# A change to a kernel

A Trainium2 kernel in Tile. Each change is traced through the code before it is run; then its result is given, and at the end why.

## The inputs

From the reference program:

~~~python
D_MODEL = 2048
BATCH = 1
SEQ = 256
DEPTH = 1
N_BRANCH = 4
BRANCH_W = 512
ML_HEADS = 4
ML_DQK = 64
ML_DV = 128
ML_CHUNK = 128
ML_CONV = 3
ATT_WINDOW = (128, 512, 2048)
ATT_DIL = (1, 4, 16)
ATT_NGROUP = 3
ATT_HEADS = 8
ATT_DH = 64
ATT_W = ATT_NGROUP * ATT_HEADS * ATT_DH
SG_CHUNK = 128
SG_GROUPS = 4
SG_DG = BRANCH_W // SG_GROUPS
POOL_WINDOWS = (2, 4, 8, 16)
POOL_DG = BRANCH_W // len(POOL_WINDOWS)
N_EGROUPS = 4
EXP_PER_GROUP = 8
N_EXPERTS = N_EGROUPS * EXP_PER_GROUP
TOP_K = 2
D_EXPERT = 512
MOE_BLOCK = 128
ALPHA = (2.0 * DEPTH) ** 0.25
BETA = (8.0 * DEPTH) ** -0.25
LN_EPS = 1e-5
NEG = -1e30
IN_SIZES = (ML_HEADS * ML_DQK, ML_HEADS * ML_DQK, ML_HEADS * ML_DV, ML_HEADS * ML_DV, 2 * 2 * ML_HEADS,
            ATT_W, ATT_W, ATT_W, BRANCH_W, BRANCH_W, BRANCH_W)
D_IN = sum(IN_SIZES)
IN_SPLITS = tuple(int(c) for c in np.cumsum(IN_SIZES)[:-1])
kernel_name = "hybrid_bidir_mlstm_dilattn_sgmlp_pool_hmoe"
_first_inputs = setup_inputs
~~~

The reference program's inputs, by name, type and shape:

~~~text
x: float32 [1, 256, 2048]
w_in: float32 [1, 2048, 7696]
ml_conv_w: float32 [1, 3, 512]
ml_gate_b: float32 [1, 2, 2, 4]
ml_norm_w: float32 [1, 512]
sg_ln_g: float32 [1, 512]
sg_ln_b: float32 [1, 512]
sg_w: float32 [1, 4, 128, 128]
sg_b: float32 [1, 4, 128]
pool_w: float32 [1, 4, 128, 128]
pool_scale: float32 [1, 512]
w_gate: float32 [1, 2048, 8192]
b_gate: float32 [1, 8192]
w_branch: float32 [1, 4, 512, 2048]
w_out: float32 [1, 2048, 2048]
ln1_g: float32 [1, 2048]
ln1_b: float32 [1, 2048]
w_router_group: float32 [1, 2048, 4]
b_router_group: float32 [1, 4]
w_router_expert: float32 [1, 2048, 32]
b_router_expert: float32 [1, 32]
w_exp_gate: float32 [1, 32, 2048, 512]
w_exp_up: float32 [1, 32, 2048, 512]
w_exp_down: float32 [1, 32, 512, 2048]
ln2_g: float32 [1, 2048]
ln2_b: float32 [1, 2048]
~~~

## The kernel

This version passes the check below. Parts that the changes do not touch are left out, as marked.

~~~python
from contextlib import ExitStack
from itertools import count
import concourse.bass as bass
import concourse.tile as tile
from concourse import mybir
from concourse.bass import ds
from concourse.masks import make_identity
from concourse._compat import with_exitstack
F32 = mybir.dt.float32
F32R = mybir.dt.float32r
I32 = mybir.dt.int32
BF = mybir.dt.bfloat16
AF = mybir.ActivationFunctionType
OP = mybir.AluOpType
AX = mybir.AxisListType.X
PSUM = bass.MemoryType.PSUM
P = 128
T = 256
D = 2048
KT = D // P
NB = 4
NE = 32
CAP = 64
DE = 512
ALPHA = 2.0 ** 0.25
EPS = 1e-5
NEG = -1e30
MQ, MV, MO, AQ, AK, AV, SU, SV, PP = 0, 512, 1024, 1552, 3088, 4624, 6160, 6672, 7184
KC = 2
RAWN, SPLN = 6, 3
IN_ORDER = [MQ, MV, MO, SU, SV, PP] + [c + 512 * g for c in (AV, AK, AQ) for g in range(3)]
MIXERS = 0, 2, 3, 1
RINGS, LATE, RESIDUAL = (5, 8, 3, 1, 1), 8, 3
TURN = (0, 5), (1, 8), (2, 3), (3, 1), (4, 1)
LAST = (0, 512), (512, 512), (1024, 512), (1536, 256), (1792, 256)
EARLY = 25, 40, 3
AHEAD = (0, 6, 12), (0, 6, 12), (0, 8), ()
START = 40
@with_exitstack
def kernel_body(ctx: ExitStack, tc: tile.TileContext, a, out):
    nc = tc.nc
    V, S, G, PE = nc.vector, nc.scalar, nc.gpsimd, nc.tensor
    def pool(name, bufs=1, **kw):
        return ctx.enter_context(tc.tile_pool(name=name, bufs=bufs, **kw))
    loads_in_order = ExitStack()
    loads_in_order.enter_context(tc.manual_schedule(engines={mybir.EngineType.SP}))
    glob = pool("glob")
# ... lines 48 to 50 left out
    splp = dense.enter_context(tc.tile_pool(name="splp", bufs=SPLN))
    rawp = dense.enter_context(tc.tile_pool(name="rawp", bufs=RAWN))
    bigm = dense.enter_context(tc.tile_pool(name="bigm", bufs=1))
    big = bigx.enter_context(tc.tile_pool(name="big", bufs=1))
    pacc = pool("pacc", 2, space=PSUM)
    psm = pool("psm", 4, space=PSUM)
    def big_tile(tag, dt, name):
        return big.tile([P, 4096], dt, tag=tag, name=name)
    def mid_tile(tag, dt, name):
        return bigm.tile([P, 12 * T if tag[-1] == "a" else 4 * T + 8], dt, tag=tag, name=name)
    def sm(name):
        return psm.tile([P, 512], F32, tag="sm", name=name)
    def acc2(name):
        return pacc.tile([P, 1024], F32, tag="acc", name=name)
    bg = []
    def tick():
        while bg:
            try:
                next(bg[0])
                return
            except StopIteration:
                bg.pop(0)
    def drain():
        while bg:
            tick()
    zeros = splp.tile([P, P], mybir.dt.bfloat16, tag="lo", name="zeros")
# ... lines 77 to 81 left out
    xl = big_tile("b2", F32R, "xl").rearrange("p (k t) -> p k t", k=KT)
    def split(hi, lo, src):
        S.activation(hi, src, AF.Copy)
        V.tensor_tensor(lo, src, hi.bitcast(F32), op=OP.subtract)
    def load_x(k0, n):
        r = rawp.tile([P, n, T], F32, tag="raw", name="xraw")
        nc.sync.dma_start(r, a["xT"].rearrange("(p k) t -> p k t", p=P)[:, k0:k0 + n])
        split(xh[:, k0:k0 + n], xl[:, k0:k0 + n], r)
    def load_split(view, k0, c0, xload=False):
        w = 512
        r = rawp.tile([P, KC, w], F32, tag="raw", name="wraw")
        h = splp.tile([P, KC, w], F32R, tag="hi", name="whi")
        l = splp.tile([P, KC, w], F32R, tag="lo", name="wlo")
# ... lines 95 to 100 left out
        if xload and k0 == KT - 2 * KC:
            started.append(G.tensor_copy(glob.tile([1, 1], F32, name="mark"), r[0:1, 0, 0:1]).ins)
# ... lines 103 to 121 left out
    def side_load(dst, src):
        with tc.issue_after(started[0]):
            nc.gpsimd.dma_start(dst, src)
    def next_block():
        while len(ready) < SPLN - 1:
            spec = next(blocks, None)
            if spec is None:
                break
            ready.append(load_split(*spec))
        return ready.pop(0)
    def dense_T(nk, rh, rl):
        ps = acc2("ps_t")
        for k0 in range(0, nk, KC):
# ... lines 135 to 144 left out
        return ps
    def dense_N(nk, rh, rl, between=None, halves=False):
        ps = [acc2("ps_n")]
        if halves:
# ... lines 149 to 174 left out
    ident = glob.tile([P, P], F32, name="ident")
    epsc = glob.tile([P, 1], F32, name="epsc")
    cols = glob.tile([P, 116], F32, name="cols")
# ... lines 178 to 181 left out
    wr = glob.tile([P, KT, 36], F32, tag="wr", name="wr")
    wrs = glob.tile([P, 2, 36], F32, name="wrs")
    g1k = glob.tile([P, KT], F32, name="g1k")
    b1k = glob.tile([P, KT], F32, name="b1k")
    rbias = glob.tile([1, 36], F32, name="rbias")
    def constants():
# ... lines 188 to 190 left out
        rows = rawp.tile([116, P], F32, tag="raw", name="rows")
# ... lines 192 to 201 left out
    def router_constants():
# ... lines 203 to 210 left out
        ones = rawp.tile([P, P], F32, tag="raw", name="ones")
        G.memset(ones, 1.0)
        wtmp = rawp.tile([P, KT, 36], F32, tag="raw", name="wtmp")
# ... lines 214 to 226 left out
    vap = pool_x.enter_context(tc.tile_pool(name="vap", bufs=1, side="right"))
    va = vap.tile([P, 3, 2, 512], F32, name="va")
    mixx = ExitStack()
    mix = mixx.enter_context(tc.tile_pool(name="mix", bufs=1, side="right"))
# ... lines 231 to 238 left out
    def conv_silu():
        for m in range(4):
            V.tensor_scalar(qk[:, m], qkp[:, m, 0:256], convw[:, m:m + 1], None, op0=OP.mult)
            for j in (1, 2):
                V.scalar_tensor_tensor(qk[:, m], qkp[:, m, j:j + 256], convw[:, 4 * j + m:4 * j + m + 1], qk[:, m],
                                       op0=OP.mult, op1=OP.add)
            yield
        S.activation(m5[:, 1032:2056], m5[:, 1032:2056], AF.Silu)
        V.tensor_scalar(m5[:, 1032:1544], m5[:, 1032:1544], 0.125, None, op0=OP.mult)
    NR = 64
    rt_ = lambda n: mix.tile([NR, T], F32, tag=n, name=n)
    gs = mix.tile([16, T], F32, name="gs")
    wgr = mix.tile([P, KT, 16], F32, name="wgr")
    wgs = mix.tile([P, KT, 48], F32R, name="wgs")
# ... lines 253 to 259 left out
        pg = sm("ps_gates")
# ... lines 261 to 267 left out
    acol = mix.tile([P, 2, NR], F32, name="acol")
    fcol = mix.tile([P, 2, NR], F32, name="fcol")
    def mlstm():
        zi, zf = rt_("zi"), rt_("zf")
        gb = mix.tile([NR, 2], F32, name="gb")
# ... lines 273 to 284 left out
        S.activation(e, e, AF.Exp, scale=-1.0)
        V.tensor_scalar(w, e, 1.0, None, op0=OP.add)
        yield
        S.activation(y, w, AF.Ln)
        V.tensor_scalar(w, w, 1.0, None, op0=OP.subtract)
        V.tensor_scalar(den, w, 0.0, None, op0=OP.is_equal)
        V.tensor_tensor(w, w, den, op=OP.add)
        yield
        V.tensor_tensor(y, y, den, op=OP.add)
        V.reciprocal(w, w)
        V.tensor_tensor(y, y, w, op=OP.mult)
        V.tensor_tensor(y, y, e, op=OP.mult)
        yield
        lf = den
        V.scalar_tensor_tensor(lf, zf, 0.0, y, op0=OP.min, op1=OP.subtract)
# ... lines 300 to 304 left out
        on = rt_("e")
        G.memset(on, 1.0)
        bc = rt_("w")
        V.tensor_tensor_scan(bc, on, fl2, 0.0, op0=OP.mult, op1=OP.add)
        aa = zi2
        V.tensor_tensor(aa, zi2, bc, op=OP.subtract)
        yield
        mm = rt_("y")
        V.tensor_tensor_scan(mm, aa, aa, 0.0, op0=OP.max, op1=OP.max)
        flr = rt_("fl2")
        V.tensor_tensor(flr, bc, mm, op=OP.add)
        S.activation(flr, flr, AF.Exp, scale=-1.0)
# ... lines 317 to 322 left out
        nm2 = mix.tile([P, T], F32R, name="nm2")
        twohot = mix.tile([P, NR], F32R, name="twohot")
# ... lines 325 to 333 left out
        stat = mix.tile([P, 8, 6], F32, name="stat")
        mv = mix.tile([P, 8, 2], F32, name="mv")
        sT, pT = {}, {}
        def weights(h, d):
            if d == 0:
# ... lines 339 to 343 left out
                sT[h] = mix.tile([P, 2, T], F32, tag="sT", name="sT", bufs=2)
# ... lines 345 to 348 left out
            for s in range(2):
                lo, hi = (s * P, T) if d == 0 else (0, (s + 1) * P)
                e1 = mix.tile([P, T], F32, tag="e1", name="e1", bufs=4)
# ... lines 352 to 359 left out
        def values(h, d):
# ... lines 361 to 368 left out
            for t in range(2):
                o = psn[:, t * 129:(t + 1) * 129]
                dn = mix.tile([P, 1], F32, tag="dn", name="dn", bufs=4)
# ... lines 372 to 389 left out
        rstd = mix.tile([P, 8], F32, name="rstd")
# ... lines 391 to 397 left out
        for h in range(4):
# ... lines 399 to 402 left out
            yt = mix.tile([P, T], F32, tag="yt", name="yt", bufs=2)
            V.scalar_tensor_tensor(yt, pt[:, :T], mlnw[:, h:h + 1], so[:, h], op0=OP.mult, op1=OP.mult)
            split(yh[:, 0, h], yl[:, 0, h], yt)
    sgw = mix.tile([P, 4, P], F32, name="sgw")
    sgr = {n: mix.tile([P, 512], F32, name=n) for n in ("sg_ln_g", "sg_ln_b", "sg_b")}
    def sg_constants():
        side_load(sgw, a["sg_wT"])
        for n, dst in sgr.items():
            r = rawp.tile([1, 512], F32, tag="raw", name="sgrow")
            side_load(r, a[n].rearrange("(o c) -> o c", o=1))
            G.partition_broadcast(dst, r)
            yield
    def spatial_gating():
        sstat = mix.tile([P, 2, 6], F32, name="sstat")
        smv = mix.tile([P, 2, 2], F32, name="smv")
        srs = mix.tile([P, 2], F32, name="srs")
# ... lines 419 to 429 left out
        for g in range(4):
# ... lines 431 to 433 left out
            yt = mix.tile([P, T], F32, tag="yt", name="yt", bufs=2)
# ... lines 435 to 439 left out
    pw = mix.tile([P, 4, P], F32, name="pw")
    pp = mix.tile([P, 4, 272], F32, name="pp")
    def pooling():
        ti = mix.tile([P, T], F32, name="ti")
        with tc.issue_after(started[0]):
            G.iota(ti, pattern=[[1, T]], base=0, channel_multiplier=0, allow_small_or_imprecise_dtypes=True)
        for g in range(4):
            h = 1 << g
            cnt = mix.tile([P, T], F32, tag="cnt", name="cnt")
            ct = mix.tile([P, T], F32, tag="ct", name="ct")
# ... lines 450 to 455 left out
            while w < 2 * h:
                n -= w
                nx = mix.tile([P, 272], F32, tag="win", name="win", bufs=2)
# ... lines 459 to 461 left out
            dd = mix.tile([P, T], F32, tag="ct", name="dd")
# ... lines 463 to 467 left out
            yt = mix.tile([P, T], F32, tag="yt", name="yt", bufs=2)
# ... lines 469 to 497 left out
    def v_rows(g, vT):
        for s in range(2):
            pt = sm("pt_v")
            for m in range(4):
                PE.transpose(pt[:, m * P:(m + 1) * P], vT[:, m, s * P:(s + 1) * P], ident)
            S.activation(va[:, g, s], pt, AF.Copy)
            yield
    for g in range(3):
        ps = dense_T(KT, xh, xl)
        vT = rawp.tile([P, 4, T], F32, tag="raw", name="vT")
# ... lines 508 to 513 left out
    att = attx.enter_context(tc.tile_pool(name="att", bufs=1, side="right", reuse_waits="tile"))
    jrow = att.tile([P, T], F32, name="jrow")
    nd = att.tile([P, 2, 512], F32, name="nd")
    icol = att.tile([P, 2], F32, name="icol")
    def distances():
# ... lines 519 to 527 left out
        for s in range(2):
            dist = att.tile([P, T], F32, tag="yta", name="dist", bufs=2)
# ... lines 530 to 534 left out
            dint = att.tile([P, P], I32, tag="dint", name="dint", bufs=2)
            V.tensor_copy(dint, dist[:, s * P:(s + 1) * P])
            for g, msk in ((1, 3), (2, 15)):
                o = nd[:, s, T + P * (g - 1):T + P * g]
                dm = att.tile([P, P], I32, tag="dint", name="dm", bufs=2)
                V.tensor_scalar(dm, dint, msk, None, op0=OP.bitwise_and)
                dmf = att.tile([P, P], F32, tag="sc", name="dmf", bufs=2)
# ... lines 542 to 548 left out
    qa, ka = (bigm.tile([P, 12, T], F32, tag=tag, name=nm) for tag, nm in (("m5a", "qa"), ("m6a", "ka")))
    q2 = [bigm.tile([P, 3, T], F32R, tag=tag, name="q2") for tag in ("m5b", "m6b")]
    k2 = att.tile([P, 2, 3, 2, T], F32R, name="k2")
# ... lines 552 to 561 left out
    def attention():
        sc, pT = {}, {}
        def parts(hp):
            S.activation(q2[0], qa[:, hp:12:4], AF.Copy)
            G.tensor_tensor(q2[1], qa[:, hp:12:4], q2[0].bitcast(F32), op=OP.subtract)
            for j in range(2):
                pr = slice(64 * j, 64 * j + 64)
                S.activation(k2[pr, 0, :, j], ka[pr, hp:12:4], AF.Copy)
                G.tensor_tensor(k2[pr, 1, :, j], ka[pr, hp:12:4], k2[pr, 0, :, j].bitcast(F32), op=OP.subtract)
        def scores(hp, s):
# ... lines 572 to 581 left out
            for j in range(2):
                slope = 2.0 ** (-(2 * hp + j + 1) / 3.0)
                t = att.tile([P, 512], F32, tag="sc", name="sc", bufs=2)
# ... lines 585 to 588 left out
                st = att.tile([P, 4], F32, tag="st", name="st", bufs=4)
# ... lines 590 to 594 left out
        def turn(hp, s, j):
            if s == 0:
                pT[hp, j] = att.tile([P, 2, 512], F32, tag="pT", name="pT", bufs=3)
            ptp = sm("pt_p")
            for b in range(4):
                PE.transpose(ptp[:, b * P:(b + 1) * P], sc[hp, s, j][:, b * P:(b + 1) * P], ident)
            S.activation(pT[hp, j][:, s], ptp, AF.Copy)
        def outputs(hp):
# ... lines 603 to 613 left out
            yt = att.tile([P, T], F32, tag="yta", name="yta", bufs=2)
# ... lines 615 to 632 left out
    rings, x1p, xk_p, ys_p, xe_p, hs_p, ex_p = [], [], [], [], [], [], []
    w1v = a["w_exp_gate"].rearrange("e (p k) f -> e p (k f)", p=P)
    w3v = a["w_exp_up"].rearrange("e (p k) f -> e p (k f)", p=P)
    w2v = a["w_exp_down"].rearrange("e (p k) c -> e p k c", p=P)
# ... lines 637 to 650 left out
    loads = list(expert_loads())
    loaded = {}
    used = [0]
    def places():
        turn = [i for i in TURN for i in [i[0]] * i[1]]
        slot = lambda i: rings[i].tile([P, 2048], F32, tag="er", name="er")
        for i in turn:
            yield slot(i)
        yield ys_p[0].tile([P, 2048], F32, tag="ys", name="er_ys")
        for s in range(2):
            yield x1p[0].tile([P, D], F32, tag=f"x1{s}", name="er_x1")
        while True:
            for i in turn:
                yield slot(i)
    place = places()
    issued = count()
    def prefetch():
        i, t = next(issued), next(place)
        src = loads[i]
        nc.sync.dma_start(t if len(src.shape) == 2 else t[:, :src.shape[1] * src.shape[2]].rearrange("p (k c) -> p k c", k=src.shape[1]), src)
        loaded[i] = t
    def eload():
        while used[0] not in loaded:
            prefetch()
        used[0] += 1
        return loaded.pop(used[0] - 1)
    def early():
        for i in range(EARLY[1]):
            if i >= EARLY[0] and (i - EARLY[0]) % EARLY[2] == 0:
                prefetch()
            yield
    def quarters(t):
        return [t[:, q * 4 * T:(q + 1) * 4 * T].rearrange("p (k t) -> p k t", k=4) for q in range(t.shape[1] // (4 * T))]
    bg.append(attention())
    gat = att
    for db in range(4):
        mer = gat.tile([P, 4 * T], F32, tag="mer", name="mer")
        for i, n in enumerate(MIXERS):
            ps = dense_T(KT, xh, xl)
            sig = gat.tile([P, 4 * T], F32, tag="sig", name="sig")
# ... lines 691 to 705 left out
        if db == 0:
            attx.close()
            pool_x.close()
            rings.append(pool("ring_e", RINGS[0], side="right", reuse_waits="tile"))
            gatx = ExitStack()
            gat = gatx.enter_context(tc.tile_pool(name="gat", bufs=1, side="right", reuse_waits="tile"))
# ... lines 712 to 715 left out
    bigx.close()
    x1p.append(pool("x1p", side="right", reuse_waits="tile"))
    rings.append(pool("ring_a", RINGS[1], side="right", reuse_waits="tile"))
    x1 = [x1p[0].tile([P, D], F32, tag=f"x1{s}", name="x1") for s in range(2)]
    def bcast_row(dst, src, row):
        nc.gpsimd.dma_start(row, src.rearrange("(o c) -> o c", o=1))
        G.partition_broadcast(dst, row)
    stat = glob.tile([P, 2, 5, 6], F32, name="lstat")
    def ln_stats(s):
        mv = glob.tile([P, 2], F32, tag="lmv", name="lmv", bufs=2)
        rs = glob.tile([P, 2], F32, tag="lrs", name="lrs", bufs=2)
        V.bn_aggr(mv, stat[:, s, 0:4])
        S.activation(rs[:, 0:1], mv[:, 1:2], AF.Sqrt, bias=epsc)
        V.reciprocal(rs[:, 0:1], rs[:, 0:1])
        V.scalar_tensor_tensor(rs[:, 1:2], mv[:, 0:1], -1.0, rs[:, 0:1], op0=OP.mult, op1=OP.mult)
        return mv, rs
    wrp = ExitStack()
    wrt = wrp.enter_context(tc.tile_pool(name="wrt", bufs=1))
    wr2 = wrt.tile([P, 12, 72], F32R, name="wr2")
    split(wr2[:, :, 0:36], wr2[:, :, 36:72], wr[:, 0:12])
    stack = glob.tile([72, 36], F32, name="stack")
    V.tensor_tensor(stack, ident[0:72, 0:36], ident[0:72, 36:72], op=OP.add)
    pl, pl2 = sm("ps_lg"), sm("ps_lg2")
    last = [None]
    def router_products(c):
        yield
        for j in range(0, 4, 2):
# ... lines 743 to 747 left out
            xt = rawp.tile([P, 2, 2, T], F32R, tag="raw", name="x1T")
# ... lines 749 to 755 left out
        if c == 2:
            S.activation(glob.tile([P, 1], F32, tag="warm", name="warm"), stat[:, 0, 2, 1:2], AF.Sqrt, bias=epsc, scale=0.0)
            lgt = rawp.tile([72, T], F32, tag="raw", name="lgt")
# ... lines 759 to 763 left out
    def last_router_products(s):
        pt = sm("pt_x1")
        for i in range(4):
            PE.transpose(pt[:, i * P:(i + 1) * P], x1[s][:, (12 + i) * P:(13 + i) * P], ident)
        xt = splp.tile([P, 512], F32, tag="lo", name="x1T")
        S.activation(xt, pt, AF.Copy)
        for i in range(4):
            last[0] = PE.matmul(pl[:, 36 * s:36 * s + 36], xt[:, i * P:(i + 1) * P], wr[:, 12 + i],
                                start=False, stop=(i == 3), skip_group_check=True)
    for c in range(4):
        cc = slice(512 * c, 512 * (c + 1))
# ... lines 775 to 787 left out
    dense.close()
    xe_p.append(pool("xep", reuse_waits="tile"))
    ys_p.append(pool("ysp", reuse_waits="tile"))
    rings.append(pool("ring_b", RINGS[2], reuse_waits="tile"))
    xk_p.append(pool("xkp", reuse_waits="tile"))
    hs_p.append(pool("hsp", reuse_waits="tile"))
    for i, n in enumerate(RINGS[3:]):
        rings.append(pool(f"ring_c{i}", n, reuse_waits="tile"))
    rt = pool("rt", 1, reuse_waits="tile")
    ex_p.append(pool("ex", 1, reuse_waits="tile"))
    iv = rt.tile([P, NE], F32, name="iv")
    i64 = rt.tile([P, CAP], F32, name="i64")
    onesb = rt.tile([P, P], BF, name="onesb")
    upper = rt.tile([P, P], BF, name="upper")
# ... lines 802 to 805 left out
    lg = rt.tile([P, 2, 36], F32, name="lg")
    for s in range(2):
        V.scalar_tensor_tensor(lg[:, s], pl[:, s * 36:(s + 1) * 36], rss[s][:, 0:1], wrs[:, 1], op0=OP.mult, op1=OP.add)
    xk = xk_p[0].tile([P, 2, KT, P], F32, name="xk")
# ... lines 810 to 813 left out
    r1 = lambda n: rt.tile([P, 2, 1], F32, name=n)
    def first_max(src, n, nm):
        mx, ix = r1("mx" + nm), r1("ix" + nm)
        eq = rt.tile([P, 2, n], F32, name="eq" + nm)
        V.tensor_reduce(mx, src, axis=AX, op=OP.max)
        for s in range(2):
            V.scalar_tensor_tensor(eq[:, s], src[:, s], mx[:, s], iv[:, :n], op0=OP.is_equal, op1=OP.mult)
        V.tensor_reduce(ix, eq, axis=AX, op=OP.min)
        return mx, ix
    wrf = wr.rearrange("p k c -> p (k c)")
# ... lines 824 to 826 left out
    products_in_order = ExitStack()
    products_in_order.enter_context(tc.manual_schedule(engines={mybir.EngineType.PE}))
    def keep_clock(t, n=1):
        n_ = t.shape[1] * t.shape[2]
        for i in range(n):
            PE.matmul(junk[0:n_], t.rearrange("p s e -> p (s e)"), wrf[:, 0:512], start=True, stop=True)
    keep_clock(lg, 2)
    gmx, gix = first_max(lg[:, :, 0:4], 4, "g")
    gneg = rt.tile([P, 2, 4], F32, name="gneg")
    for s in range(2):
        V.tensor_scalar(gneg[:, s], iv[:, :4], gix[:, s], NEG, op0=OP.not_equal, op1=OP.mult)
    le = rt.tile([P, 2, NE], F32, name="le")
# ... lines 839 to 842 left out
    oh1 = rt.tile([P, 2, NE], F32, name="oh1")
    V.tensor_tensor(oh1, iv[:, None, :].to_broadcast([P, 2, NE]), ix1.to_broadcast([P, 2, NE]), op=OP.is_equal)
    keep_clock(oh1)
    le2 = rt.tile([P, 2, NE], F32, name="le2")
# ... lines 847 to 849 left out
    asg = rt.tile([P, 2, NE], BF, name="asg")
# ... lines 851 to 856 left out
    pos = rt.tile([P, 2, NE], F32, name="pos")
    V.scalar_tensor_tensor(pos.rearrange("p s e -> p (s e)"), pp_[:, 0:64], 1.0, asg.rearrange("p s e -> p (s e)"),
                           op0=OP.add, op1=OP.mult)
    wts = rt.tile([P, 2, NE], F32, name="wts")
    cnt = rt.tile([1, NE + 1], I32, name="cnt")
    def route_weights():
        pe4 = rt.tile([P, 2, 4], F32, name="pe4")
# ... lines 864 to 866 left out
        V.tensor_reduce(psel, pe4, axis=AX, op=OP.add)
        V.reciprocal(psel, psel)
        ex, w1s, w2s = r1("ex"), r1("w1s"), r1("w2s")
        V.tensor_tensor(ex, mx2, mx1, op=OP.subtract)
        S.activation(ex, ex, AF.Exp)
        V.tensor_scalar(w1s, ex, 1.0, None, op0=OP.add)
        V.reciprocal(w1s, w1s)
        V.tensor_tensor(w2s, ex, w1s, op=OP.mult)
        V.tensor_tensor(w1s, w1s, psel, op=OP.mult)
        V.tensor_tensor(w2s, w2s, psel, op=OP.mult)
# ... lines 877 to 880 left out
        for s in range(2):
            PE.matmul(pc[:, 0:NE], onesb, asg[:, s], start=(s == 0), stop=(s == 1))
        V.tensor_copy(cnt[:, 0:NE], pc[0:1, 0:NE])
        V.tensor_reduce(cnt[:, NE:NE + 1], pc[0:1, 0:NE], axis=AX, op=OP.max)
    rows2, quarter = [], ex_p[0].tile([24, 4], F32, name="quarter")
    def load_rows():
        r = next(place)
        rows, hi = r[0:24, 0:512], r[0:24, 512:1024]
        for i in range(6):
            nc.gpsimd.dma_start(rows.rearrange("(c i) x -> i c x", i=6)[i],
                                a["ln2_b" if i % 2 else "ln2_g"].rearrange("(m c) -> m c", c=512))
        for j, k in enumerate(("ln1_g", "ln1_b")):
            nc.gpsimd.dma_start(r[24 + 4 * j:28 + 4 * j, 0:512], a[k].rearrange("(m c) -> m c", c=512))
        six = ident[0:24, 0:24].rearrange("p (c i) -> p c i", i=6)
        V.tensor_reduce(quarter, six, axis=AX, op=OP.add)
        sel = ex_p[0].tile([24, 1], F32, name="sel")
        V.tensor_reduce(sel, six[:, :, 2:4], axis=mybir.AxisListType.XY, op=OP.add)
        V.tensor_scalar(sel, sel, -1.0, None, op0=OP.mult)
        S.activation(hi.bitcast(F32R), rows, AF.Copy)
        rows2.append(glob.tile([24, 512], F32R, tag="wr", name="rows2"))
        V.scalar_tensor_tensor(rows2[0], hi, sel, rows, op0=OP.mult, op1=OP.add)
        return r[0:32, 0:512]
    def row(rows, i):
        pg = sm("ps_ln")
        n = rows.shape[0]
        PE.matmul(pg, ident[:n, i:i + 1].to_broadcast([n, P]), rows, start=True, stop=True)
        return pg
    g2 = []
    def ln2_scale():
        pgs = []
        for c in range(4):
            pgs.append(row(g2[0][0:4, 0:512], c))
            yield
        for c in range(4):
            S.activation(g2[0][:, 512 * c:512 * (c + 1)], pgs[c], AF.Copy)
        yield
    def residual(rows):
        for c in range(4):
            cc = slice(512 * c, 512 * (c + 1))
            pg = row(rows, 24 + c)
            for s in range(2):
                pr = sm("ps_r")
                V.scalar_tensor_tensor(pr.rearrange("p (q k) -> p q k", k=KT),
                                       xk[:, s, :, 32 * c:32 * (c + 1)].rearrange("p k q -> p q k"), ALPHA,
                                       pg.rearrange("p (q k) -> p q k", k=KT), op0=OP.mult, op1=OP.mult)
                V.tensor_tensor(acc[s][:, cc], acc[s][:, cc], pr, op=OP.add)
            yield
            pg = row(rows, 28 + c)
            for s in range(2):
                V.scalar_tensor_tensor(acc[s][:, cc], pg, ALPHA, acc[s][:, cc], op0=OP.mult, op1=OP.add)
            yield
    def affine(i, o, src, k):
        if i % 2:
            return S.activation(o, src, AF.Identity, bias=b1k[:, k:k + 1], scale=g1k[:, k:k + 1])
        return V.tensor_scalar(o, src, g1k[:, k:k + 1], b1k[:, k:k + 1], op0=OP.mult, op1=OP.add)
    def late_block(e, b):
        pcol = ex_p[0].tile([P, 2, 2], F32, tag="pcol", name="pcol")
        V.tensor_scalar(pcol[:, 0, :, None], pos[:, :, ds(e, 1)], float(b * CAP), None, op0=OP.subtract)
        V.tensor_copy(pcol[:, 1, :, None], wts[:, :, ds(e, 1)])
        hst = hs_p[0].tile([P, 2, DE], F32, tag="hs", name="hs_l")
        oh, ow = (hst[:, 1, o:o + 2 * CAP].rearrange("p (s c) -> p s c", s=2) for o in (4 * CAP, 6 * CAP))
        for s in range(2):
            V.tensor_scalar(oh[:, s], i64, pcol[:, 0, s:s + 1], None, op0=OP.is_equal)
            V.tensor_scalar(ow[:, s], oh[:, s], pcol[:, 1, s:s + 1], None, op0=OP.mult)
        xe = rings[2].tile([P, KT, CAP], F32, tag="er", name="xe_l")
        for k in range(0, KT, 8):
            pd = sm("ps_dl")
            for j in range(8):
                for s in range(2):
                    PE.matmul(pd[:, j * CAP:(j + 1) * CAP], xk[:, s, k + j], oh[:, s], start=(s == 0), stop=(s == 1))
            for j in range(8):
                affine(k // 8, xe[:, k + j], pd[:, j * CAP:(j + 1) * CAP], k + j)
        gu = acc2("gu_l")
        for wv, o0 in ((w1v, 0), (w3v, 512)):
            for k0 in range(0, KT, 2):
                wt = rings[2].tile([P, 1024], F32, tag="er", name="er_l")
                nc.scalar.dma_start(wt, wv[ds(e, 1), :, k0 * DE:(k0 + 2) * DE].rearrange("e p f -> (e p) f"))
                for k in range(2):
                    PE.matmul(gu[:CAP, o0:o0 + 512], xe[:, k0 + k], wt[:, k * DE:(k + 1) * DE],
                              start=(k0 + k == 0), stop=(k0 + k == KT - 1))
        hs = hst[:, 0]
        S.activation(hs[:CAP], gu[:CAP, 0:512], AF.Silu)
        V.tensor_tensor(hs[:CAP], hs[:CAP], gu[:CAP, 512:1024], op=OP.mult)
        hsk = hs[:CAP].rearrange("p (f k) -> p k f", k=4)
        pt = sm("pt_l")
        for k in range(4):
            PE.transpose(pt[:, k * CAP:(k + 1) * CAP], hsk[:, k], ident[:CAP, :CAP])
        hT = hst[:, 1, :4 * CAP].rearrange("p (k c) -> p k c", k=4)
        V.tensor_copy(hT.rearrange("p k c -> p (k c)"), pt[:, :4 * CAP])
        pt = sm("pt_l2")
        for s in range(2):
            PE.transpose(pt[:CAP, s * P:(s + 1) * P], ow[:, s], ident)
        cb = ex_p[0].tile([P, 2 * P], F32, tag="cb", name="cb_l")
        V.tensor_copy(cb[:CAP], pt[:CAP, :2 * P])
        for hf in range(2):
            py = acc2("py_l")
            for k in range(4):
                wt = rings[2].tile([P, 1024], F32, tag="er", name="er_l")
                nc.scalar.dma_start(wt, w2v[ds(e, 1), :, k, hf * 1024:(hf + 1) * 1024].rearrange("e p c -> (e p) c"))
                for c in range(2):
                    PE.matmul(py[:CAP, c * 512:(c + 1) * 512], hT[:, k], wt[:, c * 512:(c + 1) * 512],
                              start=(k == 0), stop=(k == 3))
            ys = rings[2].tile([P, 1024], F32, tag="er", name="ys_l")
            V.tensor_copy(ys[:CAP], py[:CAP])
            for s in range(2):
                for c in range(2):
                    pc = sm("ps_cl")
                    PE.matmul(pc, cb[:CAP, s * P:(s + 1) * P], ys[:CAP, c * 512:(c + 1) * 512], start=True, stop=True)
                    o = acc[s][:, hf * 1024 + c * 512:hf * 1024 + (c + 1) * 512]
                    V.tensor_tensor(o, o, pc, op=OP.add)
    def dispatch(p):
        oh = ex_p[0].tile([P, 2, 2, CAP], F32, tag="oh", name="oh", bufs=2)
        eg = slice(2 * p, 2 * p + 2)
        V.tensor_tensor(oh, i64[:, None, None, :].to_broadcast([P, 2, 2, CAP]),
                        pos[:, :, eg, None].to_broadcast([P, 2, 2, CAP]), op=OP.is_equal)
        xe = xe_p[0].tile([P, KT, 2, CAP], F32, tag="xe", name="xe")
        return xe, oh
    lastxe = [None, None]
    def dispatch_part(p, k):
        xe, oh = keep[p]
        pd = sm("ps_d")
        for j in range(4):
            for s in range(2):
                PE.matmul(pd[:, j * P:(j + 1) * P], xk[:, s, k + j], oh[:, s].rearrange("p e c -> p (e c)"),
                          start=(s == 0), stop=(s == 1))
        for j in range(4):
            lastxe[k // 4 % 2] = affine(k // 4, xe[:, k + j].rearrange("p e c -> p (e c)"), pd[:, j * P:(j + 1) * P], k + j)
    def gate_up(p, beside):
        gu = acc2("gu")
        for i, o0 in enumerate((0, 512)):
            for k0 in range(0, KT, 2):
                for f in beside.get(8 * i + k0 // 2, ()):
                    f()
                xe = keep[p][0]
                if k0 % 4 == 0:
                    wt = [eload() for j in range(2)]
                for k in range(k0, k0 + 2):
                    for j in range(2):
                        PE.matmul(gu[64 * j:64 * j + 64, o0:o0 + 512], xe[:, k, j],
                                  wt[j][:, k % 4 * DE:(k % 4 + 1) * DE], start=(k == 0), stop=(k == KT - 1))
        hst = hs_p[0].tile([P, 2, DE], F32, tag="hs", name="hs")
        hs = hst[:, 0]
        S.activation(hs, gu[:, 0:512], AF.Silu)
        V.tensor_tensor(hs, hs, gu[:, 512:1024], op=OP.mult)
        return hst
    def turn_hidden(hst):
        hT = hst[:, 1].rearrange("p (k c) -> p k c", k=4)
        hsk = hst[:, 0].rearrange("p (f k) -> p k f", k=4)
        pt = sm("pt_hs")
        for k in range(4):
            PE.transpose(pt[:, k * P:(k + 1) * P], hsk[:, k], ident)
        S.activation(hT.rearrange("p k c -> p (k c)"), pt, AF.Copy)
        return hT
    def turn_places(p):
# ... lines 1035 to 1042 left out
        cb = ex_p[0].tile([P, 2 * P], F32R, tag="cb", name="cb")
        V.tensor_copy(cb, pt[:, :2 * P])
        ws = ex_p[0].tile([P, 1], F32, tag="ws", name="ws", bufs=2)
        for j in range(2):
            V.tensor_copy(ws[64 * j:64 * j + 64], pt[64 * j:64 * j + 64, 2 * P + j:2 * P + j + 1])
        return cb, ws
    def weighed(src, ws, t):
        yh, yl = t[:, 0, 0:src.shape[1]], t[:, 1, 0:src.shape[1]]
        S.activation(yh, src, AF.Copy, scale=ws)
        V.scalar_tensor_tensor(yl, src, ws, yh.bitcast(F32), op0=OP.mult, op1=OP.subtract)
        return yh, yl
    def scale_last(c, w):
        for s in range(2):
            o = acc[s][:, c:c + w]
            V.tensor_tensor(o, o, g2[0][:, c:c + w], op=OP.mult)
    def combine(c, ys, cb, w=512, first=False, last=False):
        pcs = []
        for s in range(2):
            pcs.append(sm("ps_c")[:, 0:w])
            for i in range(2):
                PE.matmul(pcs[s], cb[:, s * P:(s + 1) * P], ys[i], start=(i == 0), stop=(i == 1))
        for s in range(2):
            o = acc[s][:, c:c + w]
            if first:
                V.tensor_copy(o, pcs[s])
            else:
                V.tensor_tensor(o, o, pcs[s], op=OP.add)
            if last:
                V.bn_stats(stat[:, s, LAST.index((c, w))], o)
        if last and (c, w) != LAST[-1]:
            scale_last(c, w)
    def down(hT):
        py = [acc2("py") for hf in range(2)]
        for k in range(4):
            wt = [eload() for j in range(2)]
            for c in range(4):
                for j in range(2):
                    PE.matmul(py[c // 2][64 * j:64 * j + 64, c % 2 * 512:(c % 2 + 1) * 512], hT[:, k, 64 * j:64 * j + 64],
                              wt[j][:, c * 512:(c + 1) * 512], start=(k == 0), stop=(k == 3))
        return [py[c // 2][:, c % 2 * 512:(c % 2 + 1) * 512] for c in range(4)]
    def down_last(hT, cb, ws):
        before = None
        for i, (c, w) in enumerate(LAST):
            py = acc2("py")
            wt = [eload() for j in range(2)]
            for k in range(4):
                for j in range(2):
                    PE.matmul(py[64 * j:64 * j + 64, 0:w], hT[:, k, 64 * j:64 * j + 64],
                              wt[j][:, k * w:(k + 1) * w], start=(k == 0), stop=(k == 3))
            if before is not None:
                combine(*before, last=True)
            before = c, weighed(py[:, 0:w], ws, ys[:, i % 2]), cb, w
        combine(*before, last=True)
    NP = NE // 2
    keep = {}
    keep[0] = dispatch(0)
    pending = []
    def later(f):
        def g():
            with tc.issue_after(lastxe[0].ins), tc.issue_after(lastxe[1].ins):
                f()
        return g
    def finish():
        combine(*pending.pop(0))
    def late_places():
        while pending:
            finish()
        with tc.If(most > CAP):
            with tc.For_i(0, NE) as e:
                n = nc.values_load(cnt[0:1, ds(e, 1)], min_val=0, max_val=T)
                for b in range(1, T // CAP):
                    with tc.If(n > b * CAP):
                        late_block(e, b)
    acc = ys = None
    for p in range(NP):
        if p == LATE:
            most = nc.values_load(cnt[0:1, NE:NE + 1], min_val=0, max_val=T)
        last = p == NP - 1
        if p == LATE + 2:
            late_places()
        beside = {i: [finish] for i in range(1, 1 + len(pending))} if p else {i: [lambda k=k: dispatch_part(0, k) for k in ks]
                                                       for i, ks in ((0, (0, 4)), (2, (8,)), (4, (12,)))}
        if p == 0:
            beside[6] = [later(route_weights)]
        if p == RESIDUAL:
            res = residual(load_rows())
            beside |= {i: [lambda: next(res)] for i in range(4, 12)}
        if p == NP - 2:
            g2.append(next(place))
            nc.gpsimd.dma_start(g2[0][0:4, 0:512], a["ln2_g"].rearrange("(m c) -> m c", c=512))
            scale2 = ln2_scale()
            beside |= {i: [lambda: next(scale2)] for i in range(4, 9)}
        hst = gate_up(p, beside)
        if last:
            S.activation(glob.tile([P, 1], F32, tag="warm", name="warm2"), hst[:, 0, 0:1], AF.Sqrt, bias=epsc, scale=0.0)
            cb, ws = turn_places(p)
            junk = sm("junk2")
            xef = keep[p][0].rearrange("p k e c -> p (k e c)")
# ... lines 1141 to 1148 left out
        cb, ws = turn_places(p)
        dispatch_part(p + 1, 8)
        py = down(hT)
        if p == 0:
            ys = ys_p[0].tile([P, 2, 2, 512], F32R, tag="ys", name="ys")
            acc = [x1p[0].tile([P, D], F32, tag=f"x1{s}", name="acc") for s in range(2)]
# ... lines 1155 to 1160 left out
    lmv = ex_p[0].tile([P, 2, 2], F32, name="lmv")
    lrs = ex_p[0].tile([P, 2], F32, name="lrs")
    lnb = ex_p[0].tile([P, 2], F32, name="lnb")
    col = ex_p[0].tile([P, 2, 4, 6], F32R, name="col")
    G.memset(col.bitcast(F32), 1.0)
    G.memset(col[:, :, :, 5].bitcast(F32), 0.0)
    ctx.enter_context(tc.manual_schedule(engines={mybir.EngineType.DVE, mybir.EngineType.SP}))
    for s in range(2):
        V.bn_aggr(lmv[:, s], stat[:, s])
    S.activation(lrs, lmv[:, :, 1], AF.Sqrt, bias=epsc)
    scale_last(*LAST[-1])
    V.reciprocal(lrs, lrs)
    V.scalar_tensor_tensor(lnb, lmv[:, :, 0], -1.0, lrs, op0=OP.mult, op1=OP.mult)
    for i in (0, 2):
        V.tensor_copy(col[:, :, :, i], lnb[:, :, None].to_broadcast([P, 2, 4]))
    V.tensor_tensor(col[:, :, :, 4], lnb[:, :, None].to_broadcast([P, 2, 4]), col[:, :, :, 0].bitcast(F32), op=OP.subtract)
    pt = sm("pt_col")
    for s in range(2):
        PE.transpose(pt[:24, s * P:(s + 1) * P], col[:, s].rearrange("p c i -> p (c i)").bitcast(F32), ident)
    lhs = hs_p[0].tile([24, 4, 2 * P], F32R, tag="hs", name="lhs")
# ... lines 1181 to 1185 left out
    for i in range(8):
        c, s = divmod(i, 2)
        cc = slice(512 * c, 512 * (c + 1))
        pg = sm("ps_b")
        PE.matmul(pg, lhs[:, c, s * P:(s + 1) * P], rows2[0], start=True, stop=True)
        o = acc[s][:, cc]
        V.scalar_tensor_tensor(o, o, lrs[:, s:s + 1], pg, op0=OP.mult, op1=OP.add)
        nc.sync.dma_start(out[s * P:(s + 1) * P, cc], o)
_SAME = ["w_in", "ml_conv_w", "ml_gate_b", "ml_norm_w", "sg_ln_g", "sg_ln_b", "sg_b", "pool_w", "pool_scale", "w_gate",
         "b_gate", "w_branch", "w_out", "ln1_g", "ln1_b", "w_router_group", "b_router_group", "w_router_expert",
         "b_router_expert", "w_exp_gate", "w_exp_up", "w_exp_down", "ln2_g", "ln2_b"]
def _layout(inputs):
    import numpy as _np
    arr = {n: _np.asarray(inputs[n])[0] for n in _SAME}
    arr["sg_b"] = arr["sg_b"].reshape(-1)
    x = _np.asarray(inputs["x"])[0]
    arr["x"] = x
    arr["xT"] = x.T
    arr["sg_wT"] = _np.asarray(inputs["sg_w"])[0].transpose(2, 0, 1)
    return {n: _np.ascontiguousarray(v) for n, v in arr.items()}
def kernel(**inputs):
# ... lines 1207 to 1213 left out
    for name, v in _layout(inputs).items():
        arrays[f"in_{name}_dram"] = v
        args[name] = nc.dram_tensor(f"in_{name}_dram", v.shape, _mybir.dt.from_np(v.dtype), kind="ExternalInput").ap()
    out = nc.dram_tensor("out_0_dram", (T, D), F32, kind="ExternalOutput").ap()
# ... lines 1218 to 1222 left out
~~~

## The check

Each version is built for the chip and then run in the instruction-level simulator with its race detector on. The run must end, and the outputs must be finite and agree with the reference within bounds. A version can fail by a data race, a semaphore race, a deadlock, NaN or inf, wrong values, a read of memory that it has not written, or a refusal by the build. The simulator fills memory that was never written with NaN and refuses most reads of bytes that still belong to an earlier tile. Tile gives a tile its slot at its first write; tiles of one tag take their slots in the order in which the code first writes them, while other ready work may be reordered; a deadlock over slots is found when the kernel is built.

## Change 1, to the kernel above

~~~diff
--- before.py
+++ after.py
@@ -179,7 +179,7 @@
     mlnw = cols[:, 64:68]
     plsc = cols[:, 68:72]
     convw = cols[:, 72:84]
-    wr = glob.tile([P, KT, 36], F32, tag="wr", name="wr")
+    wr = glob.tile([P, KT, 36], F32, name="wr")
     wrs = glob.tile([P, 2, 36], F32, name="wrs")
     g1k = glob.tile([P, KT], F32, name="g1k")
     b1k = glob.tile([P, KT], F32, name="b1k")
@@ -882,42 +882,49 @@
             PE.matmul(pc[:, 0:NE], onesb, asg[:, s], start=(s == 0), stop=(s == 1))
         V.tensor_copy(cnt[:, 0:NE], pc[0:1, 0:NE])
         V.tensor_reduce(cnt[:, NE:NE + 1], pc[0:1, 0:NE], axis=AX, op=OP.max)
-    rows2, quarter = [], ex_p[0].tile([24, 4], F32, name="quarter")
-    def load_rows():
-        r = next(place)
-        rows, hi = r[0:24, 0:512], r[0:24, 512:1024]
-        for i in range(6):
-            nc.gpsimd.dma_start(rows.rearrange("(c i) x -> i c x", i=6)[i],
-                                a["ln2_b" if i % 2 else "ln2_g"].rearrange("(m c) -> m c", c=512))
-        for j, k in enumerate(("ln1_g", "ln1_b")):
-            nc.gpsimd.dma_start(r[24 + 4 * j:28 + 4 * j, 0:512], a[k].rearrange("(m c) -> m c", c=512))
+    lnrow = wrf[0:36, 0:512]
+    rows2 = wrf[0:24, 0:512]
+    for i in range(6):
+        nc.gpsimd.dma_start(rows2.rearrange("(c i) x -> i c x", i=6)[i],
+                            a["ln2_b" if i % 2 else "ln2_g"].rearrange("(m c) -> m c", c=512))
+    for j, k in enumerate(("ln1_g", "ln1_b", "ln2_g")):
+        nc.gpsimd.dma_start(lnrow[24 + 4 * j:28 + 4 * j], a[k].rearrange("(m c) -> m c", c=512))
+    quarter = ex_p[0].tile([24, 4], F32, name="quarter")
+    sel = ex_p[0].tile([24, 1], F32, name="sel")
+    def ln_row(r):
+        pg = sm("ps_ln")
+        PE.matmul(pg, ident[:36, 24 + r:25 + r].to_broadcast([36, P]), lnrow, start=True, stop=True)
+        return pg
+    g2, rr, og = [], [], []
+    def ln2_rows():
+        pgs = []
+        for c in range(4):
+            pgs.append(ln_row(8 + c))
+            yield
+        while len(loads) - 1 not in loaded:
+            prefetch()
+        g2.append(next(place))
+        rr.append(next(place)[0:24].bitcast(F32R))
+        og.extend([next(place), next(place)])
+        for c in range(4):
+            S.activation(g2[0][:, 512 * c:512 * (c + 1)], pgs[c], AF.Copy)
         six = ident[0:24, 0:24].rearrange("p (c i) -> p c i", i=6)
         V.tensor_reduce(quarter, six, axis=AX, op=OP.add)
-        sel = ex_p[0].tile([24, 1], F32, name="sel")
         V.tensor_reduce(sel, six[:, :, 2:4], axis=mybir.AxisListType.XY, op=OP.add)
         V.tensor_scalar(sel, sel, -1.0, None, op0=OP.mult)
-        S.activation(hi.bitcast(F32R), rows, AF.Copy)
-        rows2.append(glob.tile([24, 512], F32R, tag="wr", name="rows2"))
-        V.scalar_tensor_tensor(rows2[0], hi, sel, rows, op0=OP.mult, op1=OP.add)
-        return r[0:32, 0:512]
-    def row(rows, i):
-        pg = sm("ps_ln")
-        n = rows.shape[0]
-        PE.matmul(pg, ident[:n, i:i + 1].to_broadcast([n, P]), rows, start=True, stop=True)
-        return pg
-    g2 = []
-    def ln2_scale():
-        pgs = []
-        for c in range(4):
-            pgs.append(row(g2[0][0:4, 0:512], c))
-            yield
-        for c in range(4):
-            S.activation(g2[0][:, 512 * c:512 * (c + 1)], pgs[c], AF.Copy)
-        yield
-    def residual(rows):
+        S.activation(rr[0][:, 512:1024], rows2, AF.Copy)
+        V.scalar_tensor_tensor(rr[0][:, 0:512], rr[0][:, 512:1024].bitcast(F32), sel, rows2, op0=OP.mult, op1=OP.add)
+        yield
+    def scaled(c, w, stats=False):
+        for s in range(2):
+            o = acc[s][:, c:c + w]
+            if stats:
+                V.bn_stats(stat[:, s, LAST.index((c, w))], o)
+            V.tensor_tensor(og[s][:, c:c + w], o, g2[0][:, c:c + w], op=OP.mult)
+    def residual():
         for c in range(4):
             cc = slice(512 * c, 512 * (c + 1))
-            pg = row(rows, 24 + c)
+            pg = ln_row(c)
             for s in range(2):
                 pr = sm("ps_r")
                 V.scalar_tensor_tensor(pr.rearrange("p (q k) -> p q k", k=KT),
@@ -925,7 +932,7 @@
                                        pg.rearrange("p (q k) -> p q k", k=KT), op0=OP.mult, op1=OP.mult)
                 V.tensor_tensor(acc[s][:, cc], acc[s][:, cc], pr, op=OP.add)
             yield
-            pg = row(rows, 28 + c)
+            pg = ln_row(4 + c)
             for s in range(2):
                 V.scalar_tensor_tensor(acc[s][:, cc], pg, ALPHA, acc[s][:, cc], op0=OP.mult, op1=OP.add)
             yield
@@ -954,7 +961,7 @@
         for wv, o0 in ((w1v, 0), (w3v, 512)):
             for k0 in range(0, KT, 2):
                 wt = rings[2].tile([P, 1024], F32, tag="er", name="er_l")
-                nc.scalar.dma_start(wt, wv[ds(e, 1), :, k0 * DE:(k0 + 2) * DE].rearrange("e p f -> (e p) f"))
+                nc.sync.dma_start(wt, wv[ds(e, 1), :, k0 * DE:(k0 + 2) * DE].rearrange("e p f -> (e p) f"))
                 for k in range(2):
                     PE.matmul(gu[:CAP, o0:o0 + 512], xe[:, k0 + k], wt[:, k * DE:(k + 1) * DE],
                               start=(k0 + k == 0), stop=(k0 + k == KT - 1))
@@ -970,13 +977,13 @@
         pt = sm("pt_l2")
         for s in range(2):
             PE.transpose(pt[:CAP, s * P:(s + 1) * P], ow[:, s], ident)
-        cb = ex_p[0].tile([P, 2 * P], F32, tag="cb", name="cb_l")
+        cb = rings[1].tile([P, 2 * P], F32, tag="er", name="cb_l")
         V.tensor_copy(cb[:CAP], pt[:CAP, :2 * P])
         for hf in range(2):
             py = acc2("py_l")
             for k in range(4):
                 wt = rings[2].tile([P, 1024], F32, tag="er", name="er_l")
-                nc.scalar.dma_start(wt, w2v[ds(e, 1), :, k, hf * 1024:(hf + 1) * 1024].rearrange("e p c -> (e p) c"))
+                nc.sync.dma_start(wt, w2v[ds(e, 1), :, k, hf * 1024:(hf + 1) * 1024].rearrange("e p c -> (e p) c"))
                 for c in range(2):
                     PE.matmul(py[:CAP, c * 512:(c + 1) * 512], hT[:, k], wt[:, c * 512:(c + 1) * 512],
                               start=(k == 0), stop=(k == 3))
@@ -1051,10 +1058,6 @@
         S.activation(yh, src, AF.Copy, scale=ws)
         V.scalar_tensor_tensor(yl, src, ws, yh.bitcast(F32), op0=OP.mult, op1=OP.subtract)
         return yh, yl
-    def scale_last(c, w):
-        for s in range(2):
-            o = acc[s][:, c:c + w]
-            V.tensor_tensor(o, o, g2[0][:, c:c + w], op=OP.mult)
     def combine(c, ys, cb, w=512, first=False, last=False):
         pcs = []
         for s in range(2):
@@ -1070,7 +1073,7 @@
             if last:
                 V.bn_stats(stat[:, s, LAST.index((c, w))], o)
         if last and (c, w) != LAST[-1]:
-            scale_last(c, w)
+            scaled(c, w)
     def down(hT):
         py = [acc2("py") for hf in range(2)]
         for k in range(4):
@@ -1080,7 +1083,17 @@
                     PE.matmul(py[c // 2][64 * j:64 * j + 64, c % 2 * 512:(c % 2 + 1) * 512], hT[:, k, 64 * j:64 * j + 64],
                               wt[j][:, c * 512:(c + 1) * 512], start=(k == 0), stop=(k == 3))
         return [py[c // 2][:, c % 2 * 512:(c % 2 + 1) * 512] for c in range(4)]
+    def late_places():
+        with tc.If(most > CAP):
+            with tc.For_i(0, NE) as e:
+                n = nc.values_load(cnt[0:1, ds(e, 1)], min_val=0, max_val=T)
+                for b in range(1, T // CAP):
+                    with tc.If(n > b * CAP):
+                        late_block(e, b)
+            for c, w in LAST[:-2]:
+                scaled(c, w, True)
     def down_last(hT, cb, ws):
+        products_in_order.enter_context(tc.manual_schedule(engines={mybir.EngineType.DVE}))
         before = None
         for i, (c, w) in enumerate(LAST):
             py = acc2("py")
@@ -1089,9 +1102,12 @@
                 for j in range(2):
                     PE.matmul(py[64 * j:64 * j + 64, 0:w], hT[:, k, 64 * j:64 * j + 64],
                               wt[j][:, k * w:(k + 1) * w], start=(k == 0), stop=(k == 3))
+            y = weighed(py[:, 0:w], ws, ys[:, i % 2])
+            if i == len(LAST) - 1:
+                late_places()
             if before is not None:
                 combine(*before, last=True)
-            before = c, weighed(py[:, 0:w], ws, ys[:, i % 2]), cb, w
+            before = c, y, cb, w
         combine(*before, last=True)
     NP = NE // 2
     keep = {}
@@ -1104,34 +1120,21 @@
         return g
     def finish():
         combine(*pending.pop(0))
-    def late_places():
-        while pending:
-            finish()
-        with tc.If(most > CAP):
-            with tc.For_i(0, NE) as e:
-                n = nc.values_load(cnt[0:1, ds(e, 1)], min_val=0, max_val=T)
-                for b in range(1, T // CAP):
-                    with tc.If(n > b * CAP):
-                        late_block(e, b)
     acc = ys = None
     for p in range(NP):
         if p == LATE:
             most = nc.values_load(cnt[0:1, NE:NE + 1], min_val=0, max_val=T)
         last = p == NP - 1
-        if p == LATE + 2:
-            late_places()
         beside = {i: [finish] for i in range(1, 1 + len(pending))} if p else {i: [lambda k=k: dispatch_part(0, k) for k in ks]
                                                        for i, ks in ((0, (0, 4)), (2, (8,)), (4, (12,)))}
         if p == 0:
             beside[6] = [later(route_weights)]
         if p == RESIDUAL:
-            res = residual(load_rows())
+            res = residual()
             beside |= {i: [lambda: next(res)] for i in range(4, 12)}
-        if p == NP - 2:
-            g2.append(next(place))
-            nc.gpsimd.dma_start(g2[0][0:4, 0:512], a["ln2_g"].rearrange("(m c) -> m c", c=512))
-            scale2 = ln2_scale()
-            beside |= {i: [lambda: next(scale2)] for i in range(4, 9)}
+        if last:
+            rows = ln2_rows()
+            beside |= {i: [lambda: next(rows)] for i in (4, 5, 6, 7, 10)}
         hst = gate_up(p, beside)
         if last:
             S.activation(glob.tile([P, 1], F32, tag="warm", name="warm2"), hst[:, 0, 0:1], AF.Sqrt, bias=epsc, scale=0.0)
@@ -1164,11 +1167,11 @@
     col = ex_p[0].tile([P, 2, 4, 6], F32R, name="col")
     G.memset(col.bitcast(F32), 1.0)
     G.memset(col[:, :, :, 5].bitcast(F32), 0.0)
-    ctx.enter_context(tc.manual_schedule(engines={mybir.EngineType.DVE, mybir.EngineType.SP}))
+    ctx.enter_context(tc.manual_schedule(engines={mybir.EngineType.SP}))
     for s in range(2):
         V.bn_aggr(lmv[:, s], stat[:, s])
     S.activation(lrs, lmv[:, :, 1], AF.Sqrt, bias=epsc)
-    scale_last(*LAST[-1])
+    scaled(*LAST[-1])
     V.reciprocal(lrs, lrs)
     V.scalar_tensor_tensor(lnb, lmv[:, :, 0], -1.0, lrs, op0=OP.mult, op1=OP.mult)
     for i in (0, 2):
@@ -1187,8 +1190,8 @@
         c, s = divmod(i, 2)
         cc = slice(512 * c, 512 * (c + 1))
         pg = sm("ps_b")
-        PE.matmul(pg, lhs[:, c, s * P:(s + 1) * P], rows2[0], start=True, stop=True)
-        o = acc[s][:, cc]
+        PE.matmul(pg, lhs[:, c, s * P:(s + 1) * P], rr[0][:, 0:512], start=True, stop=True)
+        o = og[s][:, cc]
         V.scalar_tensor_tensor(o, o, lrs[:, s:s + 1], pg, op0=OP.mult, op1=OP.add)
         nc.sync.dma_start(out[s * P:(s + 1) * P, cc], o)
 _SAME = ["w_in", "ml_conv_w", "ml_gate_b", "ml_norm_w", "sg_ln_g", "sg_ln_b", "sg_b", "pool_w", "pool_scale", "w_gate",
~~~

### Trace

1. Hunks in order.
- `wr` loses `tag="wr"`; its default tag is still `wr`.
- `load_rows` and `row` go. `lnrow` = `wrf[0:36, 0:512]` and `rows2` = `wrf[0:24, 0:512]` are filled by nine gpsimd DMAs. New `ln_row`, `ln2_rows` (four more `next(place)`: `g2`, `rr`, `og[0]`, `og[1]`) and `scaled`, which writes `og`.
- `residual` calls `ln_row(c)` and `ln_row(4 + c)`.
- `late_block`: weight DMAs move to `nc.sync`; `cb_l` moves from tag "cb" of `ex` to tag "er" of `rings[1]`.
- `scale_last` goes; `combine` calls `scaled`.
- `late_places` is called inside `down_last` at i = 4 and redoes `scaled(c, w, True)` for `LAST[:-2]`; DVE enters a manual schedule.
- Main loop: `ln2_rows` runs beside `gate_up` at p = 15.
- Tail: the manual schedule names SP only; the last matmul reads `rr[0][:, 0:512]`; `out` comes from `og`.

2. The rows in `wrf`. `wr` is 16 x 36 = 576 columns, so 0:512 fits. Rows 0..23 take ln2_g/ln2_b, 24..27 ln1_g, 28..31 ln1_b, 32..35 ln2_g. `ln_row(r)` picks column 24 + r of `ident[:36]`: r = 0 gives row 24, r = 7 row 31, r = 8..11 rows 32..35. All 36 rows are written before p = 3. Are the router weights overwritten too early? The printed readers (`split(wr2..., wr[:, 0:12])`, `last_router_products`, `keep_clock`) come before the DMAs and touch the same tile, so Tile orders the write after them. Any later `keep_clock` writes only `junk`. Lines 1141 to 1148 are left out. `wr` stays F32 with F32 readers; no "wr"-tagged second tile remains.

3. PSUM tag "sm" (4 slots) in `ln2_rows`. Steps 4..7 take four `ps_ln` tiles, all live until the `S.activation` copies at step 10. `finish` runs at steps 1..len(pending); the old generator also began at step 4. Steps 8 and 9 take no "sm" tile in printed code. The copies at step 10 need the slot of `g2[0]`, so PSUM release now hangs on a ring slot; step 5 follows that.

4. Position of the four new places. One turn is 5+8+3+1+1 = 18 tiles, then three extras, so index n >= 21 has position (n - 21) mod 18: 0..4 ring_e, 5..12 ring_a, 13..15 ring_b, 16 and 17 ring_c. `expert_loads` is left out; the count follows from `eload`. Pairs 0..14 take 16 + 8 = 24 loads; pair 15 takes 16 + 10 = 26. Total 15 x 24 + 26 = 386, indices 0..385. The new code takes no place mid-stream, so load n sits at place n. Pair 15: gate_up loads 360..375, down loads 376..385. Load 376 has position 355 mod 18 = 13. So 376..378 are in ring_b, 379 and 380 in ring_c, 381..385 in ring_e. Then `g2` = 386, `rr` = 387, `og` = 388 and 389, at positions 5..8: all in ring_a.

5. Can those four get slots? The previous ring_a tiles are loads 368..375 (position 347 mod 18 = 5 onward), the up weights of pair 15: 368/369 are read at steps 8 and 9, 370/371 at steps 10 and 11, 372/373 at 12 and 13. `g2[0]` needs one release, 368, done after step 9. `rr[0]` needs 369, likewise. `og` is first written in `down_last`, after all of `gate_up`. No PE instruction of steps 10..15 waits on these writes. Prefetched loads 376..378 wait on 360 and earlier in ring_b, read by step 1; 381..385 wait on 363..367, read by step 7. SP order holds no cycle.

6. Slots inside the `If` at i = 4. All weight matmuls of `down_last` precede it, so 376..378 are released and ring_b has three free slots: `xe_l` plus two rotating `er_l`/`ys_l`. ring_a holds four live tiles of eight, so `cb_l` fits, and the outer `cb` keeps its own slot for the two `combine` calls after the block. Tag "hs": `hT` was last read by the i = 4 matmuls, so `hs_l` gets the slot, and `lhs` comes later. Tag "acc": `weighed` for i = 4 is now before `late_places`, so both `py` are released for `gu_l` and `py_l`. `ys[:, 0]` (i = 4) is written after `combine` of chunk 2 read it at i = 3; `ys[:, 1]` (i = 3) stays untouched until its `combine`. No tile is held that the block needs.

7. Values through the late path. Before the block, chunks 0, 1, 2 (columns 0..1535) are combined, with stats 0..2 and `og` written. `acc` stays unscaled, since `scaled` writes `og`. If `most > CAP`, `late_block` adds to all of `acc`, and `LAST[:-2]` = those three chunks redoes stats and `og`. Chunks 3 and 4 are combined afterwards; chunk 3 is scaled in `combine`, chunk 4 by `scaled(*LAST[-1])`. `og[s]` is thus written over 0..2047 before the tail reads it, on either branch. `most` is loaded at p = 8 and `late_block` still needs `xk`, `pos`, `wts`, all in pools that stay open.

8. `rr[0]`. It is `next(place)[0:24].bitcast(F32R)` of an F32 ring tile. `S.activation` writes 512:1024 through the F32R view, the form of the old `hi.bitcast(F32R)`. `V.scalar_tensor_tensor` writes 0:512 through F32R; its inputs and `sel` all start at partition 0. The formula hi x sel + rows is unchanged. The matmul now reads an F32R view of a tile declared F32, where the old operand was declared F32R. Both writers of this tile write as F32R, and no DMA writes it. The Trainium skill does not say whether the build accepts such a view for a matmul; this stays open as a risk. `quarter` is written at step 10 of p = 15, before the `lhs` lines (left out).

9. Manual schedules. SP is under `loads_in_order` from the start, so the `nc.sync` DMAs with `ds(e, 1)` sit inside the `If` after load 385; `n` and `e` are loop values already used by the scalar queue. DVE order in `down_last` is program order: `weighed`, block, `combine`, each waiting on earlier PE work only. Where `products_in_order` closes is left out. Tail DMAs read `og` after the DVE write on the same tile, ordered by Tile.

10. Weighing. No printed line shows a certain fault: indices match, slot counts close in steps 5 and 6, and every byte of `og` is written before use. Possible faults, in order: a build refusal for the F32R view in step 8 or for the `If` under manual schedules, then a slot deadlock from left-out lines. The riskiest new access is `og` read in the tail, closed by `scaled` in `combine` and `scaled(*LAST[-1])`. The forecast is a pass.

Verdict before the run: it passes the check (chance of passing: 62 in 100).

### Result

The version passed the check.

## Why change 1 passed

A near version deadlocked:

~~~text
DeadlockException: Deadlock detected!
Tile gu_l_14970 (needed by I-14883, BassTileConditionalBlock from kernel.py::1087) is waiting for a slot of tag 'acc' of pool 'pacc' (bufs=2); only 1 of that tag's slots is held (by py_14874), but this control-flow block can't start until as many are free as its body uses.
If the tiles on a line above must be live at the same time, raise bufs= for their tag or give some of them another tag.
  line 1221, in kernel: with _tile.TileContext(nc, schedule_with_timeline_sim=True) as tc:
~~~

From that version to this one:

~~~diff
--- before.py
+++ after.py
@@ -950,5 +950,5 @@
             V.tensor_scalar(oh[:, s], i64, pcol[:, 0, s:s + 1], None, op0=OP.is_equal)
             V.tensor_scalar(ow[:, s], oh[:, s], pcol[:, 1, s:s + 1], None, op0=OP.mult)
-        xe = rings[0].tile([P, KT, CAP], F32, tag="er", name="xe_l")
+        xe = rings[2].tile([P, KT, CAP], F32, tag="er", name="xe_l")
         for k in range(0, KT, 8):
             pd = sm("ps_dl")
@@ -961,5 +961,5 @@
         for wv, o0 in ((w1v, 0), (w3v, 512)):
             for k0 in range(0, KT, 2):
-                wt = rings[0].tile([P, 1024], F32, tag="er", name="er_l")
+                wt = rings[2].tile([P, 1024], F32, tag="er", name="er_l")
                 nc.sync.dma_start(wt, wv[ds(e, 1), :, k0 * DE:(k0 + 2) * DE].rearrange("e p f -> (e p) f"))
                 for k in range(2):
@@ -978,15 +978,15 @@
         for s in range(2):
             PE.transpose(pt[:CAP, s * P:(s + 1) * P], ow[:, s], ident)
-        cb = rings[0].tile([P, 2 * P], F32, tag="er", name="cb_l")
+        cb = rings[1].tile([P, 2 * P], F32, tag="er", name="cb_l")
         V.tensor_copy(cb[:CAP], pt[:CAP, :2 * P])
         for hf in range(2):
             py = acc2("py_l")
             for k in range(4):
-                wt = rings[0].tile([P, 1024], F32, tag="er", name="er_l")
+                wt = rings[2].tile([P, 1024], F32, tag="er", name="er_l")
                 nc.sync.dma_start(wt, w2v[ds(e, 1), :, k, hf * 1024:(hf + 1) * 1024].rearrange("e p c -> (e p) c"))
                 for c in range(2):
                     PE.matmul(py[:CAP, c * 512:(c + 1) * 512], hT[:, k], wt[:, c * 512:(c + 1) * 512],
                               start=(k == 0), stop=(k == 3))
-            ys = rings[0].tile([P, 1024], F32, tag="er", name="ys_l")
+            ys = rings[2].tile([P, 1024], F32, tag="er", name="ys_l")
             V.tensor_copy(ys[:CAP], py[:CAP])
             for s in range(2):
@@ -1103,7 +1103,7 @@
                     PE.matmul(py[64 * j:64 * j + 64, 0:w], hT[:, k, 64 * j:64 * j + 64],
                               wt[j][:, k * w:(k + 1) * w], start=(k == 0), stop=(k == 3))
+            y = weighed(py[:, 0:w], ws, ys[:, i % 2])
             if i == len(LAST) - 1:
                 late_places()
-            y = weighed(py[:, 0:w], ws, ys[:, i % 2])
             if before is not None:
                 combine(*before, last=True)
~~~

The tightest place is the PSUM tag "acc" at the moved `late_places()` call. The message gives the rule: a control-flow block "can't start until as many are free as its body uses". `pacc` has two slots. The body of `late_block` takes `gu_l` once and `py_l` twice, and the message shows that one held slot already blocks it.

In the near version `late_places()` stood before `y = weighed(py[:, 0:w], ws, ys[:, i % 2])`. The held tile `py_14874` is the i = 4 `py`: the i = 3 `py` was read by `weighed` on its own trip, while the i = 4 `py` was written by the matmuls before the block and read only by `weighed` after it. The block is scheduled as one unit, and `down_last` puts DVE under a manual schedule, which step 9 reads as program order. The DVE half of `weighed` therefore stayed behind the block, while the block waited for the slot that `weighed` frees.

This version puts `weighed` before `if i == len(LAST) - 1: late_places()`. The other lines that differ move the block's ring tiles from `rings[0]` to `rings[2]` and `rings[1]`, and the message names none of those pools. The i = 3 `py` was read by `weighed` on its own trip, the i = 4 `py` is read just before the block, so both slots are free. The two `combine` calls after the block read `ys` and `cb` and take only "sm" tiles. In the original kernel the block ran at `p == LATE + 2`, before that trip's `gate_up` took `gu`. A run on the chip: not run.

The trace in hindsight. Step 6 decided it: "`weighed` for i = 4 is now before `late_places`, so both `py` are released for `gu_l` and `py_l`". One clause of step 9 is false: DVE does not wait on "earlier PE work only", since the DVE half of `weighed` reads `yh`, which `S.activation` writes, and the block also waits on its own weight DMAs and on ScalarE. The order it gives still holds. Steps 4 and 5 rested on left-out lines: the 386 loads (15 x 24 + 26) were inferred from `eload`, with `expert_loads` and the middle of the main loop unprinted; the positions recount correctly on that total. Steps 2 and 9 leaned on left-out lines for later `wr` readers and for where `products_in_order` closes. The pass settles, for the build and the simulator, the F32R view `rr[0][:, 0:512]` of step 8, the `If` under manual schedules, and the slot doubts of step 10.

To carry over. When a `tc.If` block is moved into the middle of a loop, list each pool tag its body allocates and check that no tile of that tag is written before the block and last read after it, unless the slots left free still cover what the body uses.
